# A change to a kernel

A Trainium2 kernel in raw Bass. Each change is traced through the code before it is run; then its result is given, and at the end why.

## The inputs

From the reference program:

~~~python
D_MODEL = 1024
BATCH = 1
SEQ = 512
DEPTH = 1
D_MIX = D_MODEL
D_A = D_MIX // 2
D_B = D_MIX - D_A
N_HEADS_A = 8
HEAD_DIM_A = D_A // N_HEADS_A
N_GROUPS_B = 8
GROUP_DIM_B = D_B // N_GROUPS_B
CHUNK = 128
CONV_WIDTH = 31
D_IN = 2 * D_A + 2 * D_B
D_FF = -(-8 * D_MODEL // (3 * 256)) * 256
N_MOD = 6
EPS = 1e-6
DEPTH_2 = 2
HEAD_DIM = 64
FOX_HEADS = 8
NSA_HEADS = 8
NSA_KV_GROUPS = 2
NSA_GROUP_SIZE = NSA_HEADS // NSA_KV_GROUPS
CMP_BLOCK = 32
CMP_STRIDE = 16
SLC_BLOCK = 64
N_SELECT = 16
WINDOW = 512
Q_BLOCK = 128
POOL_WINDOWS = (2, 4, 8, 16)
POOL_GROUP = D_MODEL // len(POOL_WINDOWS)
FFN_HIDDEN = -(-8 * D_MODEL // (3 * 256)) * 256
RMS_EPS = 1e-6
NEG_INF = -1e30
BIG = 1e30
N_EVEN = (DEPTH_2 + 1) // 2
N_ODD = DEPTH_2 // 2
MIX_WIDTH = (FOX_HEADS + NSA_HEADS) * HEAD_DIM
KV_DIM = NSA_KV_GROUPS * HEAD_DIM
IN_COLS = sum(IN_SIZES)
_drawn_inputs = setup_inputs
def setup_inputs(seed=0):
    out = dict(first_inputs(seed))
    for name, value in second_inputs(seed + 1).items():
        if name != "x":
            out[name + "_2"] = value
    return out
def setup_inputs(seed=0):
    import zlib
    import numpy as np
    out = dict(_drawn_inputs(seed))
    spreads = {}
    factors = {'b_in': 4.644, 'a_ln_g': 4.483, 'a_ln_b': 8.0, 'b_conv_b': 4.27, 'b_gn_b': 6.684}
    for name, (base, spread) in spreads.items():
        noise = np.random.default_rng([zlib.crc32(name.encode()), seed]).standard_normal(out[name].shape)
        drawn = base * np.exp(spread * noise) if base else spread * noise
        out[name] = __import__('jax').numpy.asarray(drawn.astype(out[name].dtype))
    for name, factor in factors.items():
        out[name] = (out[name] * factor).astype(out[name].dtype)
    return out
~~~

## The kernel

This version passes the check below. Parts that the changes do not touch are left out, as marked.

~~~python
from contextlib import ExitStack
import numpy as np
import concourse.bass as bass
from concourse import mybir
F32 = mybir.dt.float32
F32R = mybir.dt.float32r
ALU = mybir.AluOpType
ACT = mybir.ActivationFunctionType
P = 128
S = 512
D = 1024
C = D // P
TC = S // P
DA = D // 2
CA = DA // P
# ... lines 16 to 20 left out
KH = CF // 2
NH = 8
# ... lines 23 to 28 stand in the diff
          ("gn_b", 4), ("conv_b", 4), ("conv_w", 4 * TAPS), ("on_a", 4), ("on_b", 4), ("norm_g2", 64),
          ("pool_s", 8)]
COL = {}
_at = 0
for _n, _w in _SIZES:
# ... lines 34 to 44 stand in the diff
    _b += 0 if _n == "pool" else 4 * G[_n]
    _o += 8 if _n == "pool" else (2 if _n.startswith("ffo") else 4) * G[_n]
def build_program(nc, xT, vec, ada_w, w_in, w_out, ffi, ffo, ln_rows, ws, bs, att_w, att_out, bf, pe, w1, w2,
                  pool_w, f2i, f2o, outT):
    ctx = ExitStack()
    with ctx:
        def sb(name, shape, dt=F32):
            return ctx.enter_context(nc.sbuf_tensor(name, shape, dt))
        def sem(name):
            return ctx.enter_context(nc.semaphore(name))
        RAW = [sb(f"raw{i}", [P, KH * P]) for i in range(4)]
        WH = [sb(f"w_hi{i}", [P, KH * P], F32R) for i in range(2)]
        WL = [sb(f"w_lo{i}", [P, KH * P], F32R) for i in range(2)]
        X = sb("x_res", [P, C, S])
# ... lines 59 to 61 left out
        TMP2 = sb("tmp2", [P, 2, S])
        VEC = sb("vec_sb", [P, NVEC])
        MOD = sb("mod", [P, 64])
        GS = sb("gs", [P, 3, C])
        PG = sb("pool_gs", [P, C])
        CACT = sb("c_act", [P, C])
        IDN = sb("ident", [P, P])
        ONE = sb("ones", [P, P])
        STAT = sb("stat", [P, 16])
        NHALF = sb("nhalf", [P, 4])
        ACC = TMP2[:, 0, :]
# ... lines 73 to 79 stand in the diff
            U = lb("u_act", [P, CA, S])
            V = lb("v_act", [P, CA, S])
            Y = lb("y_pad", [P, CA, S + TAPS - 1])
            SIG = lb("sig", [P, S])
            CV = lb("conv", [P, CA, S])
# ... lines 85 to 88 left out
            YA = lb("ya", [P, CA, S])
            GD = lb("gd", [P, P])
            GSEL = lb("gsel", [P, 2])
            SELG = lb("selg", [GB, CA, P])
            BN = lb("bn", [P, TC, 6])
# ... lines 94 to 99 stand in the diff
            with ExitStack() as sub:
# ... lines 101 to 111 left out
            FB = lb2("fox_bias", [P, 2, 10 * P])
# ... lines 113 to 117 left out
            VF = lb2("vf", [P, S])
            VST = lb2("v_slc_tok", [P, TC, P])
            VWT = lb2("v_win_tok", [P, TC, P])
            FQ = lb2("fq", [P, S])
            FK = lb2("fk", [P, S])
            NQ = lb2("nq", [P, S])
# ... lines 124 to 136 left out
        with ExitStack() as life:
# ... lines 138 to 141 left out
            M = lb3("m_out", [P, C, S])
# ... lines 143 to 148 left out
        ld = [sem(f"raw_loaded{i}") for i in range(4)]
# ... lines 150 to 155 stand in the diff
            "const_ready", "pool_chain", "c_ready", "mod_ready"))
        store_done = sem("store_done")
        wait_held = sem("wait_held")
        x_ready = sem("x_final")
        n_ms = sem("norm_mean_square")
        n_rs = sem("norm_power")
        n_dg = sem("norm_diagonal")
        n_rb = sem("norm_broadcast")
        n_sq = sem("norm_squares")
        n_used = sem("norm_squares_summed")
        n_acc = sem("norm_running_sum")
        n_t = sem("normed_chunk")
# ... lines 168 to 187 stand in the diff
        def split_lo(n, par, s, kc):
            nc.vector.wait_ge(whi, n + 1)
            nc.vector.tensor_tensor(WL[par][:, 0:kc * P], RAW[s][:, 0:kc * P],
                                    WH[par][:, 0:kc * P].bitcast(F32), ALU.subtract).then_inc(wlo, 1)
# ... lines 192 to 204 left out
        def phase_splits(name, eng, step, evac):
            kc, nxt = kc_of(name), follow(name)
# ... lines 207 to 222 left out
        def block(n, par, kc, hi, lo, k0, bank, start, stop, ready=None):
# ... lines 224 to 239 left out
        def pe_down(name, hid_ready):
            with nc.tensor.Fori(0, G[name]) as g:
                for t in range(4):
                    if t % 2 == 0:
                        nc.tensor.wait_ge(ev[t // 2], O0[name] // 2 + g)
# ... lines 245 to 267 stand in the diff
                                    IDN[:, :].rearrange("p (i t) -> p i t", i=1).to_broadcast([P, TC, P]),
                                    STAT[:, 4:8].rearrange("p (i t) -> p i t", t=1).to_broadcast([P, TC, P]),
                                    ALU.mult).then_inc(n_dg, 1)
# ... lines 271 to 282 stand in the diff
                if shift is None:
                    nc.scalar.activation(HH[:, k0 + k, :], TMP[:, k % 2, :], ACT.Copy).then_inc(n_hi, 1)
# ... lines 285 to 287 left out
        def dve_parts(nj_, K, src, gain, k0=0, shift=None):
# ... lines 289 to 321 left out
        def act_m(nj_, name, m, b, done, gain, sqscale=None):
            nc.scalar.wait_ge(mm, done)
            nc.scalar.activation(M[:, bass.ds(m, 1), :], PS[b][:, :].rearrange("p (a s) -> p a s", a=1), ACT.Copy,
                                 scale=gain)
# ... lines 326 to 347 left out
        xs = [sem(f"x_renewed{j}") for j in range(5)]
# ... lines 349 to 368 left out
        j1 = {k: sem("p1_" + k) for k in (
            "vt", "vtc", "bn", "bna", "msv", "rsv", "ln1", "ln", "conv", "gm", "xc", "sq", "var", "v32", "sd", "rc",
            "r8t", "r8", "gb", "gx", "yb", "sp", "ya1", "ya")}
# ... lines 372 to 387 left out
        def _(sp):
# ... lines 389 to 417 stand in the diff
                        sp.wait_ge(wlo, N0[name] + 4 * g + s - 3)
                        load(s, src[bass.ds(base + 4 * g + s, 1), :, :].rearrange("a p n -> (a p) n"), width)
            sp.wait_ge(wlo, 16)
            load(0, w_out[0], C * P)
            for s in range(1, 4):
                sp.wait_ge(raw_used, 61 + s)
                load(s, w_out[s], C * P)
            stream("w_out", w_out, C * P, first=1)
            stream("ffi0", ffi, C * P)
            stream("ffo0", ffo, KH * P)
            stream("att5", att_w, C * P)
# ... lines 429 to 432 left out
            for s in range(4):
# ... lines 434 to 440 stand in the diff
            for k in range(C):
                sp.wait_ge(xs[4], k + 1)
                sp.dma_start(outT[:, k, :], X[:, k, :]).then_inc(store_done, 16)
            sp.wait_ge(store_done, 16 * C)
        @blk.gpsimd
        def _(pool):
            cnt = [0]
            def chain(ins):
                cnt[0] += 1
                ins.then_inc(pool_chain, 1)
                pool.wait_ge(pool_chain, cnt[0])
# ... lines 452 to 461 left out
            chain(pool.memset(SELG[:, :, :], 0.0))
            sg = SELG[:, :, :].rearrange("g c (h d) -> g c h d", h=2)
# ... lines 464 to 480 stand in the diff
            chain(pool.memset(W2B[:, :, :], 0.0))
# ... lines 482 to 498 left out
            chain(pool.memset(GTS[:, :, :, :], 1.0))
# ... lines 500 to 505 stand in the diff
                    for i in range(TC):
                        pool.wait_ge(a6["fb"], 8 * it + 4 * half + i + 1)
                        pool.sem_inc(wait_held, 1)
                        dst = FB[:, half, foff(i) + i * P:foff(i) + (i + 1) * P]
                        pool.affine_select(out=dst, in_=dst, compare_op=ALU.is_ge, fill=NEG, base=0,
                                           pattern=[[-1, P]], channel_multiplier=1).then_inc(a6["fbm"], 1)
            for r, q in (("r1", "q1"), ("r2", "q2")):
                pool_rsqrt(nj[r])
                if q == "q2":
                    for w in range(4):
                        chain(pool.iota(PINV[:, w, :], pattern=[[1, S]], base=1, channel_multiplier=0,
                                        allow_small_or_imprecise_dtypes=True))
# ... lines 518 to 548 stand in the diff
                if i >= 2:
                    pe_.wait_ge(j1["vtc"], i - 1)
# ... lines 551 to 560 stand in the diff
            for c in range(CA):
                pe_.wait_ge(j1["sq"], c + 1)
                for i in range(TC):
# ... lines 564 to 569 stand in the diff
                if c >= 2:
# ... lines 571 to 582 left out
            for c in range(CA):
# ... lines 584 to 593 stand in the diff
                    if t == 0:
# ... lines 595 to 607 stand in the diff
                block(N0[name] + 4 * g + t, t % 2, C, HH, HL, 0, PS[t % 2], True, True, ready)
            lin("att5", 0, 0, nj["q0"].lo)
# ... lines 610 to 645 left out
            with pe_.Fori(0, 4) as it:
# ... lines 647 to 680 left out
                def pv(x):
# ... lines 682 to 684 left out
                    bank = PS[6] if kind == "fox" else PS[7]
                    dst = bank[q, i * P:(i + 1) * P]
                    if kind == "cmp":
                        m = pe_.matmul(dst, VCT[:, q], PT[0:NCMP, x % 3, 0:P], start=True, stop=False,
                                       skip_group_check=True)
# ... lines 690 to 716 left out
            with pe_.Fori(0, G["att_out"]) as g:
                for t in range(4):
                    if t == 0:
# ... lines 720 to 737 stand in the diff
                    pe_.wait_ge(ev[mo], O0["pool"] // 2 + gr)
                    for k in range(2):
                        m = pe_.matmul(PS[mo][:, :], RAW[gr][:, (2 * mo + k) * P:(2 * mo + k + 1) * P],
                                       PIN[:, 2 * gr + k, :], start=(k == 0), stop=(k == 1))
# ... lines 742 to 767 stand in the diff
                b, c = n % 2, n // 2
# ... lines 769 to 773 left out
                elif n < 12:
# ... lines 775 to 780 stand in the diff
            for c in range(CA):
# ... lines 782 to 784 left out
                act.activation(TMP[:, c % 2, :], CV[:, c, :], ACT.Square).then_inc(j1["sq"], 1)
            act.wait_ge(j1["v32"], 1)
# ... lines 787 to 799 stand in the diff
            act_parts(nj["n2"], C, shift=lambda k: MOD[:, 24 + k:25 + k])
# ... lines 801 to 807 stand in the diff
                bank, b = PS[t % 2], t % 2
                if (g, t) == (0, 0):
                    act.wait_ge(ld_att, 16 * 7)
                    act.activation(LX, bank[0:NH, :], ACT.Identity, bias=BF[:, 0:1]).then_inc(ev[b], 1)
                    act.wait_ge(a5["abs"], 1)
                    act.activation(LE, LA, ACT.Exp, scale=-1.0).then_inc(a5["ex"], 1)
# ... lines 814 to 878 left out
            def evac6(g, t):
                act.wait_ge(mm, N0["att6"] + 4 * g + t + 1)
                bank, b = PS[t % 2], t % 2
                dst = (FQ, FK, VF, NQ)[t]
# ... lines 883 to 886 left out
            def m_phase(name, r, norm_col):
# ... lines 888 to 891 left out
                else:
                    phase_splits(name, act, act_step, lambda g, t: act_m(
# ... lines 894 to 935 stand in the diff
                c, k = taps[done[0]]
# ... lines 937 to 939 left out
                else:
                    dve.wait_ge(j1["conv"], done[0])
                    ins = dve.scalar_tensor_tensor(CV[:, c, :], Y[:, c, k:k + S], w, CV[:, c, :], ALU.mult, ALU.add)
                ins.then_inc(j1["conv"], 1)
# ... lines 944 to 950 stand in the diff
                    c = n // 2
                    dve.wait_ge(ev[1], c + 2)
                    dve.wait_ge(mm, n)
                    dve.scalar_tensor_tensor(Y[:, c, TAPS - 1:], PS[0][:, :], vcol("b_in", n - 1), SIG[:, :],
# ... lines 955 to 972 stand in the diff
            for i in range(TC):
# ... lines 974 to 976 left out
            dve.tensor_scalar(STAT[:, 8:12], MV[:, :, 1], EPS, None, ALU.add).then_inc(j1["msv"], 1)
# ... lines 978 to 982 left out
            for i in range(TC):
                dve.scalar_tensor_tensor(VT[:, i, :], VT[:, i, :], MV[:, i, 0:1], LNR[:, 0, :], ALU.subtract,
                                         ALU.mult).then_inc(j1["ln1"], 1)
            for i in range(TC):
                dve.wait_ge(j1["ln1"], i + 1)
                dve.scalar_tensor_tensor(VT[:, i, :], VT[:, i, :], STAT[:, 12 + i:13 + i], LNR[:, 1, :], ALU.mult,
                                         ALU.add).then_inc(j1["ln"], 1)
            dve.wait_ge(j1["var"], CA)
# ... lines 991 to 996 stand in the diff
            for c in range(CA):
                dve.wait_ge(j1["sp"], c + 1)
                dve.tensor_tensor(YA[:, c, :].rearrange("p (i t) -> p i t", i=TC),
                                  PS[2 + c % 2][:, :].rearrange("p (i t) -> p i t", i=TC),
                                  BS[:, c:c + 1, :].to_broadcast([P, TC, P]), ALU.add).then_inc(j1["ya1"], 1)
                dve.wait_ge(j1["ya1"], c + 1)
                dve.tensor_tensor(YA[:, c, :], YA[:, c, :], U[:, c, :], ALU.mult).then_inc(j1["ya"], 1)
# ... lines 1004 to 1018 stand in the diff
            dve.wait_ge(ff[0]["hid_lo"], CF)
# ... lines 1020 to 1026 stand in the diff
                    dve.wait_ge(xs[0], k - 1)
                dve.scalar_tensor_tensor(TMP[:, k % 2, :], X[:, k, :], GS[:, 2, k:k + 1], RB[:, :], ALU.mult,
# ... lines 1029 to 1035 stand in the diff
                done_n = N0["att5"] + 4 * g + t + 1
                if (g, t) == (0, 0):
                    dve.wait_ge(ev[0], O0["att5"] // 2 + 1)
                    dve.scalar_tensor_tensor(LA, LX, -1.0, LX, ALU.mult, ALU.max).then_inc(a5["abs"], 1)
# ... lines 1040 to 1044 left out
                elif t in (2, 3) and g == 0:
# ... lines 1046 to 1048 left out
                    src = PS[t % 2][:, :].rearrange("p (n j) -> p n j", j=16)
# ... lines 1050 to 1125 left out
            def m_phase(name, r):
                dve_clear_acc(nj[r])
                if name.startswith("ffo"):
                    phase_splits(name, dve, dve_step, lambda g, t: dve_m(nj[r], name, 2 * g + t // 2, t // 2, g) if t % 2 else None)
# ... lines 1130 to 1146 stand in the diff
            dve.reciprocal(PINV[:, :, 0:16], PINV[:, :, 0:16]).then_inc(p10["inv"], 1)
            for w in range(4):
                dve.memset(PINV[:, w, 16:S], 0.5 ** (w + 1)).then_inc(p10["inv"], 1)
            for k in range(C):
                dve.scalar_tensor_tensor(PUT[:, k, :], X[:, k, :], vcol("norm_g2", 32 + k), RB[:, :], ALU.mult,
                                         ALU.mult).then_inc(p10["u"], 1)
            for k in range(C):
# ... lines 1154 to 1164 left out
                dve.tensor_tensor(PTM[:, k % 2, :], PTM[:, k % 2, :], PINV[:, k // 2, :], ALU.mult).then_inc(p10["e"], 1)
# ... lines 1166 to 1168 left out
            for o in range(C):
# ... lines 1170 to 1184 stand in the diff
    return w.reshape(k // P, P, m // P, P).transpose(2, 1, 0, 3).reshape(m // P, P, k)
# ... lines 1186 to 1189 left out
def _layout(a):
# ... lines 1191 to 1213 left out
    ow = np.concatenate([ow[:512], ow[512:].reshape(2, 4, DH, D).transpose(1, 0, 2, 3).reshape(512, D)])
# ... lines 1215 to 1221 stand in the diff
        "att_out": _blocks(ow), "bf": a["fox_b_f_2"][0].reshape(NH, 1), "pe": a["nsa_cmp_pe_2"][0].transpose(2, 0, 1),
# ... lines 1223 to 1240 left out
~~~

## The check

Each version is built for the chip and then run in the instruction-level simulator with its race detector on. The run must end, and the outputs must be finite and agree with the reference within bounds. A version can fail by a data race, a semaphore race, a deadlock, NaN or inf, wrong values, a read of memory that it has not written, or a refusal by the build. The simulator fills memory that was never written with NaN and refuses most reads of bytes that still belong to an earlier tile.

## Change 1, to the kernel above

~~~diff
--- before.py
+++ after.py
@@ -23,6 +23,7 @@
 DH = 64
 NCMP = (S // 16) - 1
 CMPB = 32
+DVE_TAPS = 8
 EPS = 1e-6
 NEG = -1e30
 _SIZES = [("c", 8), ("ada_b", 64), ("norm1", 8), ("norm2", 8), ("normf", 8), ("b_in", 16), ("gn_g", 4),
@@ -34,11 +35,15 @@
     COL[_n] = _at
     _at += _w
 NVEC = _at
-R_ADA, R_P1 = 0, 4
+ADA_N = 8
+ADA_A = 2 * C
+ADA_B = (ADA_N - 2) * C
+R_P1 = ADA_A // 4
+EXTRA = [0, 0, ADA_B // 2 - 8, ADA_B // 2 - 8]
 G = {"w_out": 2, "ffi0": 11, "ffo0": 4, "att5": 2, "att6": 4, "att_out": 2, "ffi1": 11, "ffo1": 4,
      "pool": 1, "ffi2": 11, "ffo2": 4}
 ROUND, N0, O0 = {}, {}, {}
-_r, _b, _o = R_P1 + 16, 16, 2 + 16
+_r, _b, _o = R_P1 + 8, 16, 2 + 16
 for _n in ("w_out", "ffi0", "ffo0", "att5", "att6", "att_out", "ffi1", "ffo1", "pool", "ffi2", "ffo2"):
     ROUND[_n], N0[_n], O0[_n] = _r, _b, _o
     _r += G[_n]
@@ -73,7 +78,7 @@
         DG = TMP2[:, 1, :]
         LX, LA, LE, NG = TMP[0:NH, 0, :], TMP[0:NH, 1, :], TMP2[0:NH, 0, :], TMP2[0:3 * NH, 1, :]
         PS = [ctx.enter_context(nc.psum_tensor(f"bank{i}", [P, S], F32)) for i in range(8)]
-        NS, RB, ADA = PS[6], PS[7], PS[5]
+        NS, RB = PS[6], PS[7]
         with ExitStack() as life:
             def lb(name, shape, dt=F32):
                 return life.enter_context(nc.sbuf_tensor(name, shape, dt))
@@ -94,6 +99,7 @@
             MV = lb("mv", [P, TC, 2])
             R32 = lb("r32", [P, 3, 32])
             R8 = lb("r8", [GB, S])
+            AAC = lb("ada_acc", [P, ADA_N, D])
         with ExitStack() as life:
             def lb2(name, shape, dt=F32):
                 return life.enter_context(nc.sbuf_tensor(name, shape, dt))
@@ -150,6 +156,9 @@
         whi, wlo, mm = sem("w_hi_ready"), sem("w_lo_ready"), sem("block_multiplied")
         ev = [sem(f"bank{i}_evacuated") for i in range(2)]
         raw_used = sem("raw_block_used")
+        ada_used = sem("ada_block_added")
+        ada_mul = sem("ada_block_multiplied")
+        ada_sum = sem("ada_vector_summed")
         ld_x, ld_vec, ld_ln, ld_ws, ld_bs, ld_att = (sem(n) for n in (
             "x_loaded", "vec_loaded", "ln_loaded", "ws_loaded", "bs_loaded", "att_const_loaded"))
         const_ready, pool_chain, c_ready, mod_ready = (sem(n) for n in (
@@ -168,20 +177,21 @@
         n_hi = sem("normed_chunk_hi")
         n_lo = sem("normed_chunk_lo")
         class Norm:
-            def __init__(self, count, at):
+            def __init__(self, count, at, n_acc_):
                 self.count = count
                 self.sq, self.used, self.acc, self.t, self.hi, self.lo = at
-        kinds = (("n1", C, C, 0, C, C, C), ("na", CA, CA, 0, CA, CA, CA), ("nb", CA, CA, 0, CA, CA, CA),
-                 ("n2", C, 1, C + 1, C, C, C), ("nf", C, 1, C + 1, C, 0, 0), ("q0", C, C, 0, C, C, C),
-                 ("r1", 0, 1, C + 1, C, 0, 0), ("q1", C, C, 0, C, C, C), ("r2", 0, 1, C + 1, C, 0, 0),
-                 ("q2", C, C, 0, 0, 0, 0), ("r3", 0, 1, C + 1, C, 0, 0), ("q3", C, C, 0, C, C, C),
+                self.acc_end = at[2] + n_acc_
+        kinds = (("n1", C, 1, C - 1, C, C, C), ("na", CA, 1, CA - 1, CA, CA, CA), ("nb", CA, 1, CA - 1, CA, CA, CA),
+                 ("n2", C, 1, C + 1, C, C, C), ("nf", C, 1, C + 1, C, 0, 0), ("q0", C, 1, C - 1, C, C, C),
+                 ("r1", 0, 1, C + 1, C, 0, 0), ("q1", C, 1, C - 1, C, C, C), ("r2", 0, 1, C + 1, C, 0, 0),
+                 ("q2", C, 1, C - 1, 0, 0, 0), ("r3", 0, 1, C + 1, C, 0, 0), ("q3", C, 1, C - 1, C, C, C),
                  ("r4", 0, 1, C + 1, C, 0, 0))
         nj, at = {}, [0] * 6
         for q, (k, *counts) in enumerate(kinds):
-            nj[k] = Norm(q + 1, at)
+            nj[k] = Norm(q + 1, at, counts[2])
             at = [a + b for a, b in zip(at, counts)]
-        def split_hi(n, par, s, kc, rnd, first=False):
-            nc.scalar.wait_ge(ld[s], 16 * (rnd + 1))
+        def split_hi(n, par, s, kc, rnd, first=False, p1=False):
+            nc.scalar.wait_ge(ld[s], 16 * (rnd + 1 + (0 if p1 else EXTRA[s])))
             if not first:
                 nc.scalar.wait_ge(mm, n - 1)
             nc.scalar.activation(WH[par][:, 0:kc * P], RAW[s][:, 0:kc * P], ACT.Copy).then_inc(whi, 1)
@@ -245,23 +255,16 @@
                     nc.tensor.wait_ge(hid_ready, KH * (t % 2 + 1))
                     block(N0[name] + 4 * g + t, t % 2, KH, FH, FL, KH * (t % 2), PS[t // 2],
                           t % 2 == 0, t % 2 == 1)
-        def pe_sum_direct(nj_, K, ring):
-            for k in range(K):
-                nc.tensor.wait_ge(n_sq, nj_.sq + k + 1)
-                for i in range(TC):
-                    m = nc.tensor.matmul(NS[:, i:i + 1], ring[:, k % 2, i * P:(i + 1) * P], ONE[:, 0:1],
-                                         start=(k == 0 and i == 0), stop=(k == K - 1), skip_group_check=True)
-                m.then_inc(n_used, 1)
-        def pe_sum_acc(nj_, K):
-            nc.tensor.wait_ge(n_acc, nj_.acc + K + 1)
+        def pe_sum(nj_):
+            nc.tensor.wait_ge(n_acc, nj_.acc_end)
             for i in range(TC):
                 m = nc.tensor.matmul(NS[:, i:i + 1], ACC[:, i * P:(i + 1) * P], ONE[:, 0:1], start=True, stop=True)
             m.then_inc(n_used, 1)
         def pe_bcast(nj_):
             nc.tensor.wait_ge(n_dg, nj_.count)
             nc.tensor.matmul(RB[:, :], ONE[:, :], DG, start=True, stop=True).then_inc(n_rb, 1)
-        def dve_diag(nj_, used, width):
-            nc.vector.wait_ge(n_used, nj_.used + used)
+        def dve_diag(nj_, width):
+            nc.vector.wait_ge(n_used, nj_.used + 1)
             nc.vector.tensor_scalar(STAT[:, 0:4], NS[:, 0:4], 1.0 / width, EPS, ALU.mult, ALU.add).then_inc(n_ms, 1)
             nc.vector.wait_ge(n_rs, nj_.count)
             nc.vector.tensor_tensor(DG.rearrange("p (i t) -> p i t", i=TC),
@@ -271,12 +274,21 @@
         def pool_rsqrt(nj_):
             nc.gpsimd.wait_ge(n_ms, nj_.count)
             nc.gpsimd.tensor_tensor(STAT[:, 4:8], STAT[:, 0:4], NHALF[:, 0:4], ALU.pow).then_inc(n_rs, 1)
-        def act_squares(nj_, K, src, ready, ring):
+        def sq_p1(k):
+            return (U if k < CA else V)[:, k % CA, :]
+        def sq_m(k):
+            return M[:, k, :]
+        def act_squares(nj_, K, src, ready, dst):
             for k in range(K):
                 ready(k)
-                if k >= 2:
-                    nc.scalar.wait_ge(n_used, nj_.used + k - 1)
-                nc.scalar.activation(ring[:, k % 2, :], src(k), ACT.Square).then_inc(n_sq, 1)
+                nc.scalar.activation(dst(k), src(k), ACT.Square).then_inc(n_sq, 1)
+        def pool_sum(nj_, K, sq):
+            nc.gpsimd.wait_ge(n_sq, nj_.sq + 1)
+            for k in range(1, K):
+                nc.gpsimd.wait_ge(n_sq, nj_.sq + k + 1)
+                if k > 1:
+                    nc.gpsimd.wait_ge(n_acc, nj_.acc + k - 1)
+                nc.gpsimd.tensor_tensor(ACC, sq(k), sq(0) if k == 1 else ACC, ALU.add).then_inc(n_acc, 1)
         def act_parts(nj_, K, k0=0, shift=None):
             for k in range(K):
                 nc.scalar.wait_ge(n_t, nj_.t + k + 1)
@@ -389,29 +401,39 @@
             sp.dma_start(VEC[:, :], vec).then_inc(ld_vec, 16)
             def load(s, src, width):
                 sp.dma_start(RAW[s][:, 0:width], src).then_inc(ld[s], 16)
+            def ada_block(i):
+                return ada_w[bass.ds(i, 1), :, :].rearrange("a p n -> (a p) n")
             for s in range(4):
-                load(s, ada_w[s], C * P)
+                load(s, ada_w[s], D)
             sp.dma_start(X[:, :, :], xT).then_inc(ld_x, 16)
             with sp.Fori(1, 4) as r:
                 for s in range(4):
                     sp.wait_ge(raw_used, 4 * (r - 1) + s + 1)
-                    load(s, ada_w[bass.ds(4 * r + s, 1), :, :].rearrange("a p n -> (a p) n"), C * P)
-            sp.wait_ge(raw_used, 13)
-            load(0, w_in[0], C * P)
-            for s in range(1, 4):
-                sp.wait_ge(raw_used, 13 + s)
-                load(s, ada_w[15 + s], C * P)
+                    load(s, ada_block(4 * r + s), D)
+            for s in range(4):
+                sp.wait_ge(raw_used, ADA_A - 3 + s)
+                load(s, w_in[s] if s < 2 else ada_w[ADA_A + s - 2], D)
+            with sp.Fori(0, 7) as q:
+                for t in range(2):
+                    sp.wait_ge(wlo, 2 * q + t + 1)
+                    load(t, w_in[bass.ds(2 * q + t + 2, 1), :, :].rearrange("a p n -> (a p) n"), D)
+                    for i in range(3 * t, 3 * t + 3):
+                        sp.wait_ge(ada_used, 6 * q + i + 1)
+                        load(2 + i % 2, ada_block(6 * q + i + ADA_A + 2), D)
+            for t in range(2):
+                sp.wait_ge(wlo, 15 + t)
+                load(t, w_out[t], C * P)
+                for i in range(ADA_B - 4 + 3 * t, min(ADA_B - 1 + 3 * t, ADA_B)):
+                    sp.wait_ge(ada_used, i - 1)
+                    load(2 + i % 2, ada_w[ADA_A + i], D)
             sp.dma_start(LNR[:, :, :], ln_rows.rearrange("(o a) n -> o a n", o=1).to_broadcast([P, 2, DA])).then_inc(ld_ln, 16)
             sp.dma_start(WS[:, :, :], ws).then_inc(ld_ws, 16)
             for h in range(HA):
                 half = h % 2
                 sp.dma_start(BS[64 * half:64 * half + 64, h // 2, :], bs[h:h + 1, :].to_broadcast([64, P])).then_inc(ld_bs, 16)
-            with sp.Fori(1, 16) as st:
-                sp.wait_ge(wlo, st)
-                load(0, w_in[bass.ds(st, 1), :, :].rearrange("a p n -> (a p) n"), C * P)
-                for s in range(1, 4):
-                    sp.wait_ge(raw_used, 3 * st + 13 + s)
-                    load(s, ada_w[bass.ds(3 * st + 15 + s, 1), :, :].rearrange("a p n -> (a p) n"), C * P)
+            for s in range(2, 4):
+                sp.wait_ge(ada_used, ADA_B - 3 + s)
+                load(s, w_out[s], C * P)
             def stream(name, src, width, base=0, first=0):
                 with sp.Fori(first, G[name]) as g:
                     for s in range(4):
@@ -434,7 +456,7 @@
                 sp.wait_ge(wlo, N0["ffi2"] - 3 + s)
                 load(s, pool_w[s], 4 * P)
             for s in range(4):
-                sp.wait_ge(raw_used, 64 + s + 1)
+                sp.wait_ge(raw_used, ADA_A + s + 1)
                 load(s, f2i[44 + s], C * P)
             stream("ffi2", f2i, C * P, base=44, first=1)
             stream("ffo2", f2o, KH * P, base=16)
@@ -464,17 +486,28 @@
             chain(pool.affine_select(out=sg, in_=sg, compare_op=ALU.not_equal, fill=1.0, base=0,
                                      pattern=[[-2, CA], [-1, 2], [0, 64]], channel_multiplier=1))
             chain(pool.memset(Y[:, :, 0:TAPS - 1], 0.0))
+            chain(pool.memset(AAC[:, 2:, :], 0.0))
             pool.memset(ONE[:, :], 1.0).then_inc(const_ready, 1)
             for b in range(2):
                 pool.sem_inc(ev[b], 1)
+            pool_sum(nj["n1"], C, sq_p1)
+            pool_rsqrt(nj["n1"])
+            with pool.Fori(0, ADA_N - 2) as j:
+                acc = AAC[:, bass.ds(2 + j, 1), :].rearrange("p a n -> p (a n)")
+                for k in range(C):
+                    pool.wait_ge(ada_mul, 8 * j + k + 1)
+                    if k:
+                        pool.wait_ge(ada_used, 8 * j + k)
+                    pool.sem_inc(wait_held, 1)
+                    pool.tensor_tensor(acc, RAW[2 + k % 2][:, 0:D], acc, ALU.add).then_inc(ada_used, 1)
             pool.wait_ge(ld_ws, 16)
             pool.affine_select(out=WS[:, :, :], in_=WS[:, :, :], compare_op=ALU.is_ge, fill=0.0, base=0,
                                pattern=[[0, HA], [1, P]], channel_multiplier=-1).then_inc(const_ready, 1)
-            pool_rsqrt(nj["n1"])
             pool.wait_ge(j1["msv"], 1)
             pool.tensor_tensor(STAT[:, 12:16], STAT[:, 8:12], NHALF[:, :], ALU.pow).then_inc(j1["rsv"], 1)
-            pool_rsqrt(nj["na"])
-            pool_rsqrt(nj["nb"])
+            for q, sq in (("na", sq_p1), ("nb", lambda k: sq_p1(CA + k))):
+                pool_sum(nj[q], CA, sq)
+                pool_rsqrt(nj[q])
             pool_rsqrt(nj["n2"])
             pool_rsqrt(nj["nf"])
             chain(pool.memset(W1B[:, :, :, :], 0.0))
@@ -500,6 +533,7 @@
             for h in range(NH):
                 chain(pool.memset(SL[:, h:h + 1], 2.0 ** -(h + 1)))
             pool.nop().then_inc(const_ready, 1) if False else pool.memset(STAT[:, 15:16], 0.0).then_inc(const_ready, 1)
+            pool_sum(nj["q0"], C, sq_m)
             pool_rsqrt(nj["q0"])
             with pool.Fori(0, 4) as it:
                 for half in range(2):
@@ -518,31 +552,29 @@
                     for w in range(4):
                         chain(pool.tensor_scalar(PINV[:, w, :], PINV[:, w, :], float(2 ** (w + 1)), None, ALU.min))
                     pool.memset(PCS[:, :, 0:16], 0.0).then_inc(p10["z"], 1)
+                pool_sum(nj[q], C, sq_m)
                 pool_rsqrt(nj[q])
             pool_rsqrt(nj["r3"])
+            pool_sum(nj["q3"], C, sq_m)
             pool_rsqrt(nj["q3"])
             pool_rsqrt(nj["r4"])
         @blk.tensor
         def _(pe_):
-            def ada(s, col, rnd):
-                pe_.wait_ge(ld[s], 16 * (rnd + 1))
+            def ada_sums(j, bank, sem_, count):
+                pe_.wait_ge(sem_, count)
                 for k in range(C):
-                    m = pe_.matmul(ADA[:, bass.ds(col, 1)], RAW[s][:, k * P:(k + 1) * P], CACT[:, k:k + 1],
-                                   start=(k == 0), stop=(k == C - 1))
-                m.then_inc(raw_used, 1)
+                    m = pe_.matmul(bank[:, C * j + k:C * j + k + 1], AAC[:, j, k * P:(k + 1) * P], ONE[:, 0:1],
+                                   start=True, stop=True)
+                m.then_inc(ada_sum, 1)
             pe_.wait_ge(const_ready, 1)
-            pe_sum_direct(nj["n1"], C, TMP2)
-            pe_.wait_ge(c_ready, 1)
-            with pe_.Fori(0, 4) as r:
-                for s in range(4):
-                    ada(s, 4 * r + s, r)
+            pe_sum(nj["n1"])
+            for j in range(2):
+                ada_sums(j, PS[5], raw_used, C * (j + 1))
             pe_bcast(nj["n1"])
             with pe_.Fori(0, 4) as g:
                 for t in range(4):
                     pe_.wait_ge(ev[t % 2], 2 * g + t // 2 + 1)
                     block(4 * g + t, t % 2, C, HH, HL, 0, PS[t % 2], True, True, nj["n1"].lo if t == 0 else None)
-                    for s in range(1, 4):
-                        ada(s, 12 * g + 3 * t + 15 + s, 4 * g + t + 4)
             pe_.wait_ge(ev[0], 7)
             pe_.wait_ge(ev[1], 7)
             for i in range(TC):
@@ -551,10 +583,11 @@
                 for c in range(CA):
                     m = pe_.transpose(PS[2 + i % 2][:, c * P:(c + 1) * P], V[:, c, i * P:(i + 1) * P], IDN[:, :])
                 m.then_inc(j1["vt"], 1)
+            pe_.wait_ge(ev[0], 9)
+            for j in range(2, 6):
+                ada_sums(j, PS[0], ada_used, C * (j - 1))
             for c in range(CA):
                 pe_.wait_ge(j1["conv"], TAPS * (c + 1))
-                if c == 0:
-                    pe_.wait_ge(mod_ready, 4)
                 if c >= 2:
                     pe_.wait_ge(j1["xc"], c - 1)
                 pe_.matmul(PS[4 + c % 2][:, :], GD[:, :], CV[:, c, :], start=True, stop=True).then_inc(j1["gm"], 1)
@@ -564,6 +597,8 @@
                     m = pe_.matmul(NS[:, 8 * i + 2 * c:8 * i + 2 * c + 2], TMP[:, c % 2, i * P:(i + 1) * P],
                                    GSEL[:, :], start=True, stop=True)
                 m.then_inc(j1["var"], 1)
+            for j in range(6, ADA_N):
+                ada_sums(j, PS[0], ada_used, C * (j - 1))
             pe_.wait_ge(const_ready, 2)
             pe_.wait_ge(j1["ln"], TC)
             for c in range(CA):
@@ -584,10 +619,11 @@
                 if c >= 2:
                     pe_.wait_ge(j1["gx"], c - 1)
                 pe_.matmul(PS[4 + c % 2][:, :], SELG[:, c, :], R8[:, :], start=True, stop=True).then_inc(j1["gb"], 1)
-            pe_sum_direct(nj["na"], CA, TMP2)
+            pe_sum(nj["na"])
             pe_bcast(nj["na"])
-            pe_sum_direct(nj["nb"], CA, TMP2)
+            pe_sum(nj["nb"])
             pe_bcast(nj["nb"])
+            pe_.wait_ge(mod_ready, 4)
             with pe_.Fori(0, G["w_out"]) as g:
                 for t in range(4):
                     pe_.wait_ge(ev[t % 2], O0["w_out"] // 2 + 2 * g + t // 2)
@@ -595,13 +631,13 @@
                         pe_.wait_ge(n_lo, nj["na"].lo + CA)
                         pe_.wait_ge(n_lo, nj["nb"].lo + CA)
                     block(N0["w_out"] + 4 * g + t, t % 2, C, HH, HL, 0, PS[t % 2], True, True)
-            pe_sum_acc(nj["n2"], C)
+            pe_sum(nj["n2"])
             pe_bcast(nj["n2"])
             pe_phase("ffi0", HH, HL, nj["n2"].lo)
             pe_down("ffo0", ff[0]["hid_lo"])
-            pe_sum_acc(nj["nf"], C)
+            pe_sum(nj["nf"])
             pe_bcast(nj["nf"])
-            pe_sum_direct(nj["q0"], C, TMP2)
+            pe_sum(nj["q0"])
             pe_bcast(nj["q0"])
             def lin(name, g, t, ready=None):
                 pe_.wait_ge(ev[t % 2], O0[name] // 2 + 2 * g + t // 2)
@@ -720,18 +756,18 @@
                         pe_.wait_ge(a6["ol"], 8)
                     pe_.wait_ge(ev[t % 2], O0["att_out"] // 2 + 2 * g + t // 2)
                     block(N0["att_out"] + 4 * g + t, t % 2, C, AH, AL, 0, PS[t % 2], True, True)
-            pe_sum_acc(nj["r1"], C)
+            pe_sum(nj["r1"])
             pe_bcast(nj["r1"])
-            pe_sum_direct(nj["q1"], C, TMP2)
+            pe_sum(nj["q1"])
             pe_bcast(nj["q1"])
             pe_phase("ffi1", HH, HL, nj["q1"].lo)
             pe_down("ffo1", ff[1]["hid_lo"])
-            pe_sum_acc(nj["r2"], C)
+            pe_sum(nj["r2"])
             pe_bcast(nj["r2"])
-            pe_sum_direct(nj["q2"], C, TMP2)
+            pe_sum(nj["q2"])
             pe_bcast(nj["q2"])
             for gr in range(4):
-                pe_.wait_ge(ld[gr], 16 * (ROUND["pool"] + 1))
+                pe_.wait_ge(ld[gr], 16 * (ROUND["pool"] + 1 + EXTRA[gr]))
                 pe_.wait_ge(p10["in"], 2 * gr + 2)
                 for mo in range(2):
                     o = 2 * gr + mo
@@ -742,26 +778,26 @@
                     if mo == 0:
                         m.then_inc(p10["d"], 1)
                 m.then_inc(raw_used, 1)
-            pe_sum_acc(nj["r3"], C)
+            pe_sum(nj["r3"])
             pe_bcast(nj["r3"])
-            pe_sum_direct(nj["q3"], C, TMP2)
+            pe_sum(nj["q3"])
             pe_bcast(nj["q3"])
             pe_phase("ffi2", HH, HL, nj["q3"].lo)
             pe_down("ffo2", ff[2]["hid_lo"])
-            pe_sum_acc(nj["r4"], C)
+            pe_sum(nj["r4"])
             pe_bcast(nj["r4"])
         @blk.scalar
         def _(act):
             act.wait_ge(ld_vec, 16)
             act.activation(CACT[:, :], VEC[:, COL["c"]:COL["c"] + C], ACT.Silu).then_inc(c_ready, 1)
             act.wait_ge(ld_x, 16)
-            act_squares(nj["n1"], C, lambda k: X[:, k, :], lambda k: None, TMP2)
-            split_hi(0, 0, 0, C, R_P1, first=True)
+            act_squares(nj["n1"], C, lambda k: X[:, k, :], lambda k: None, sq_p1)
+            split_hi(0, 0, 0, C, R_P1, first=True, p1=True)
+            split_hi(1, 1, 1, C, R_P1, first=True, p1=True)
             act_parts(nj["n1"], C, shift=lambda k: MOD[:, k:k + 1])
-            split_hi(1, 1, 0, C, R_P1 + 1, first=True)
             for n in range(16):
                 if n < 14:
-                    split_hi(n + 2, n % 2, 0, C, R_P1 + n + 2)
+                    split_hi(n + 2, n % 2, n % 2, C, R_P1 + (n + 2) // 2, p1=True)
                 else:
                     split_hi(n + 2, n % 2, n - 14, C, ROUND["w_out"])
                 act.wait_ge(mm, n + 1)
@@ -775,6 +811,10 @@
                     act.activation(V[:, n - 8, :], PS[b][:, :], ACT.Gelu, bias=vcol("b_in", n)).then_inc(ev[b], 1)
                 else:
                     act.activation(U[:, n - 12, :], PS[b][:, :], ACT.Gelu, bias=vcol("b_in", n)).then_inc(ev[b], 1)
+                for i in range(3 * n, 3 * n + 3):
+                    act.wait_ge(ld[2 + i % 2], 16 * (R_P1 + i // 2 + 1))
+                    act.activation(RAW[2 + i % 2][:, 0:D], RAW[2 + i % 2][:, 0:D], ACT.Copy,
+                                   scale=CACT[:, i % C:i % C + 1]).then_inc(ada_mul, 1)
             for i in range(TC):
                 act.wait_ge(j1["vt"], i + 1)
                 act.activation(VT[:, i, :], PS[2 + i % 2][:, :], ACT.Copy).then_inc(j1["vtc"], 1)
@@ -787,13 +827,13 @@
             act.activation(R32[:, 1, :], R32[:, 0, :], ACT.Sqrt).then_inc(j1["sd"], 1)
             act.wait_ge(j1["r8t"], 1)
             act.activation(R8[:, :], RB[0:GB, :], ACT.Copy).then_inc(j1["r8"], 1)
-            act_squares(nj["na"], CA, lambda k: YA[:, k, :], lambda k: act.wait_ge(j1["ya"], k + 1), TMP2)
+            act_squares(nj["na"], CA, lambda k: YA[:, k, :], lambda k: act.wait_ge(j1["ya"], k + 1), sq_p1)
             act_parts(nj["na"], CA)
             for c in range(CA):
                 act.wait_ge(j1["gx"], c + 1)
                 act.activation(CV[:, c, :], CV[:, c, :], ACT.Silu, bias=vcol("gn_b", c),
                                scale=vcol("gn_g", c)).then_inc(j1["yb"], 1)
-            act_squares(nj["nb"], CA, lambda k: CV[:, k, :], lambda k: act.wait_ge(j1["yb"], k + 1), TMP2)
+            act_squares(nj["nb"], CA, lambda k: CV[:, k, :], lambda k: act.wait_ge(j1["yb"], k + 1), lambda k: sq_p1(CA + k))
             act_parts(nj["nb"], CA, k0=CA)
             phase_splits("w_out", act, act_step,
                          lambda g, t: act_gated(nj["n2"], "w_out", 4 * g + t, t % 2, 2 * g + t // 2))
@@ -801,7 +841,7 @@
             phase_splits("ffi0", act, act_step, lambda g, t: act_ffi("ffi0", ff[0], g, t))
             phase_splits("ffo0", act, act_step,
                          lambda g, t: act_gated(nj["nf"], "ffo0", 2 * g + t // 2, t // 2, g) if t % 2 else None)
-            act_squares(nj["q0"], C, lambda k: X[:, k, :], lambda k: act.wait_ge(xs[0], k + 1), TMP2)
+            act_squares(nj["q0"], C, lambda k: X[:, k, :], lambda k: act.wait_ge(xs[0], k + 1), sq_m)
             act_parts(nj["q0"], C)
             def evac5(g, t):
                 act.wait_ge(mm, N0["att5"] + 4 * g + t + 1)
@@ -894,42 +934,52 @@
                         nj[r], name, 4 * g + t, t % 2, N0[name] + 4 * g + t + 1,
                         VEC[:, bass.ds(COL["norm_g2"] + norm_col + 4 * g + t, 1)]))
             m_phase("att_out", "r1", 8)
-            act_squares(nj["q1"], C, lambda k: X[:, k, :], lambda k: act.wait_ge(xs[1], k + 1), TMP2)
+            act_squares(nj["q1"], C, lambda k: X[:, k, :], lambda k: act.wait_ge(xs[1], k + 1), sq_m)
             act_parts(nj["q1"], C)
             phase_splits("ffi1", act, act_step, lambda g, t: act_ffi("ffi1", ff[1], g, t))
             m_phase("ffo1", "r2", 24)
-            act_squares(nj["q2"], C, lambda k: X[:, k, :], lambda k: act.wait_ge(xs[2], k + 1), TMP2)
+            act_squares(nj["q2"], C, lambda k: X[:, k, :], lambda k: act.wait_ge(xs[2], k + 1), sq_m)
             for o in range(C):
                 gr, mo = divmod(o, 2)
                 if mo == 0:
                     act.wait_ge(p10["d"], gr + 1)
                 else:
-                    act.wait_ge(raw_used, 64 + gr + 1)
+                    act.wait_ge(raw_used, ADA_A + gr + 1)
                 act.activation(M[:, o, :], PS[mo][:, :], ACT.Copy, scale=PG[:, o:o + 1])
                 act.wait_ge(n_acc, nj["r3"].acc + o)
                 act.activation(TMP[:, mo, :], PS[mo][:, :], ACT.Square, scale=vcol("pool_s", o)).then_inc(ev[mo], 1)
             split_hi(N0["ffi2"], 0, 0, C, ROUND["ffi2"])
             split_hi(N0["ffi2"] + 1, 1, 1, C, ROUND["ffi2"])
-            act_squares(nj["q3"], C, lambda k: X[:, k, :], lambda k: act.wait_ge(xs[3], k + 1), TMP2)
+            act_squares(nj["q3"], C, lambda k: X[:, k, :], lambda k: act.wait_ge(xs[3], k + 1), sq_m)
             act_parts(nj["q3"], C)
             phase_splits("ffi2", act, act_step, lambda g, t: act_ffi("ffi2", ff[2], g, t))
             m_phase("ffo2", "r4", 56)
         @blk.vector
         def _(dve):
-            dve.wait_ge(const_ready, 1)
-            dve_diag(nj["n1"], C, D)
-            dve.wait_ge(ld_vec, 16)
-            dve.wait_ge(raw_used, 16)
-            dve.tensor_tensor(MOD[:, 0:16], ADA[:, 0:16], VEC[:, COL["ada_b"]:COL["ada_b"] + 16], ALU.add).then_inc(mod_ready, 1)
+            dve.memset(AAC[:, 0:2, :], 0.0).then_inc(mod_ready, 1)
             dve.wait_ge(mod_ready, 1)
+            dve.wait_ge(c_ready, 1)
+            for i in range(ADA_A):
+                dve.wait_ge(ld[i % 4], 16 * (i // 4 + 1))
+                if i:
+                    dve.wait_ge(raw_used, i)
+                j, k = divmod(i, C)
+                dve.scalar_tensor_tensor(AAC[:, j, :], RAW[i % 4][:, 0:D], CACT[:, k:k + 1], AAC[:, j, :], ALU.mult,
+                                         ALU.add).then_inc(raw_used, 1)
+                if i == ADA_A - 4:
+                    dve.wait_ge(const_ready, 1)
+                    dve_diag(nj["n1"], D)
+            split_lo(0, 0, 0, C)
+            split_lo(1, 1, 1, C)
+            dve.wait_ge(ada_sum, 2)
+            dve.tensor_tensor(MOD[:, 0:16], PS[5][:, 0:16], VEC[:, COL["ada_b"]:COL["ada_b"] + 16], ALU.add).then_inc(mod_ready, 1)
+            dve.wait_ge(mod_ready, 2)
             def gain(slot, scale0, norm):
                 return dve.scalar_tensor_tensor(GS[:, slot, :], MOD[:, scale0:scale0 + C], 1.0,
                                                 VEC[:, COL[norm]:COL[norm] + C], ALU.add, ALU.mult)
             gain(0, 8, "norm1").then_inc(mod_ready, 1)
-            dve.wait_ge(mod_ready, 2)
+            dve.wait_ge(mod_ready, 3)
             dve_parts(nj["n1"], C, lambda k: X[:, k, :], lambda k: GS[:, 0, k:k + 1], shift=lambda k: MOD[:, k:k + 1])
-            split_lo(0, 0, 0, C)
-            split_lo(1, 1, 0, C)
             taps = [(c, k) for c in range(CA) for k in range(TAPS)]
             done = [0]
             def tap():
@@ -944,7 +994,7 @@
                 done[0] += 1
             for n in range(16):
                 if n < 14:
-                    split_lo(n + 2, n % 2, 0, C)
+                    split_lo(n + 2, n % 2, n % 2, C)
                 else:
                     split_lo(n + 2, n % 2, n - 14, C)
                 if n < 8 and n % 2:
@@ -955,18 +1005,11 @@
                                              ALU.add, ALU.mult).then_inc(ev[0], 1)
                     dve.wait_ge(ev[0], c + 2)
                 if n >= 1:
-                    for _ in range(9 if n > 1 else 6):
+                    for _ in range(DVE_TAPS):
                         if done[0] < len(taps) and (n >= 7 or taps[done[0]][0] <= (n - 1) // 2):
                             tap()
             while done[0] < len(taps):
                 tap()
-            dve.wait_ge(raw_used, 64)
-            dve.tensor_tensor(MOD[:, 16:64], ADA[:, 16:64], VEC[:, COL["ada_b"] + 16:COL["ada_b"] + 64], ALU.add).then_inc(mod_ready, 1)
-            dve.tensor_tensor(PG[:, :], VEC[:, COL["pool_s"]:COL["pool_s"] + C],
-                              VEC[:, COL["norm_g2"] + 40:COL["norm_g2"] + 48], ALU.mult).then_inc(mod_ready, 1)
-            dve.wait_ge(mod_ready, 3)
-            gain(1, 32, "norm2").then_inc(mod_ready, 1)
-            gain(2, 56, "normf").then_inc(mod_ready, 1)
             for i in range(TC):
                 dve.wait_ge(j1["vtc"], i + 1)
                 dve.bn_stats(BN[:, i, :], VT[:, i, :]).then_inc(j1["bn"], 1)
@@ -991,6 +1034,13 @@
             dve.tensor_scalar(R32[:, 0, :], NS[:, 0:32], EPS, None, ALU.add).then_inc(j1["v32"], 1)
             dve.wait_ge(j1["sd"], 1)
             dve.reciprocal(R32[:, 2, :], R32[:, 1, :]).then_inc(j1["rc"], 1)
+            dve.wait_ge(ada_sum, ADA_N)
+            dve.tensor_tensor(MOD[:, 16:64], PS[0][:, 16:64], VEC[:, COL["ada_b"] + 16:COL["ada_b"] + 64], ALU.add).then_inc(mod_ready, 1)
+            dve.tensor_tensor(PG[:, :], VEC[:, COL["pool_s"]:COL["pool_s"] + C],
+                              VEC[:, COL["norm_g2"] + 40:COL["norm_g2"] + 48], ALU.mult).then_inc(mod_ready, 1)
+            dve.wait_ge(mod_ready, 5)
+            gain(1, 32, "norm2").then_inc(mod_ready, 1)
+            gain(2, 56, "normf").then_inc(mod_ready, 1)
             dve.wait_ge(ld_bs, 16 * HA)
             dve.wait_ge(ev[0], 9)
             dve.wait_ge(ev[1], 9)
@@ -1004,15 +1054,15 @@
             for c in range(CA):
                 dve.wait_ge(j1["gb"], c + 1)
                 dve.tensor_tensor(CV[:, c, :], CV[:, c, :], PS[4 + c % 2][:, :], ALU.mult).then_inc(j1["gx"], 1)
-            dve_diag(nj["na"], CA, DA)
+            dve_diag(nj["na"], DA)
             dve_parts(nj["na"], CA, lambda k: YA[:, k, :], lambda k: vcol("on_a", k))
-            dve_diag(nj["nb"], CA, DA)
+            dve_diag(nj["nb"], DA)
             dve_parts(nj["nb"], CA, lambda k: CV[:, k, :], lambda k: vcol("on_b", k), k0=CA)
             dve_clear_acc(nj["n2"])
-            dve.wait_ge(mod_ready, 6)
+            dve.wait_ge(mod_ready, 7)
             phase_splits("w_out", dve, dve_step, lambda g, t: dve_gated(
                 nj["n2"], "w_out", (4 * g + t, N0["w_out"] + 4 * g + t + 1), t % 2, 16))
-            dve_diag(nj["n2"], 1, D)
+            dve_diag(nj["n2"], D)
             dve_parts(nj["n2"], C, lambda k: X[:, k, :], lambda k: GS[:, 1, k:k + 1],
                       shift=lambda k: MOD[:, 24 + k:25 + k])
             phase_splits("ffi0", dve, dve_step, lambda g, t: dve_ffi("ffi0", ff[0], g, t))
@@ -1020,7 +1070,7 @@
             dve_clear_acc(nj["nf"])
             phase_splits("ffo0", dve, dve_step, lambda g, t: dve_gated(
                 nj["nf"], "ffo0", (2 * g + t // 2, N0["ffo0"] + 4 * g + t + 1), t // 2, 40) if t % 2 else None)
-            dve_diag(nj["nf"], 1, D)
+            dve_diag(nj["nf"], D)
             dve.wait_ge(n_rb, nj["nf"].count)
             for k in range(C):
                 if k >= 2:
@@ -1029,7 +1079,7 @@
                                          ALU.mult).then_inc(n_t, 1)
                 dve.wait_ge(n_t, nj["nf"].t + k + 1)
                 dve.tensor_scalar(X[:, k, :], TMP[:, k % 2, :], MOD[:, 48 + k:49 + k], None, ALU.add).then_inc(xs[0], 1)
-            dve_diag(nj["q0"], C, D)
+            dve_diag(nj["q0"], D)
             dve.wait_ge(xs[0], C)
             dve_parts(nj["q0"], C, lambda k: X[:, k, :], lambda k: vcol("norm_g2", k))
             def evac5(g, t):
@@ -1130,17 +1180,17 @@
                 else:
                     phase_splits(name, dve, dve_step, lambda g, t: dve_m(nj[r], name, 4 * g + t, t % 2, 2 * g + t // 2))
             m_phase("att_out", "r1")
-            dve_diag(nj["r1"], 1, D)
+            dve_diag(nj["r1"], D)
             dve_add_normed(nj["r1"], xs[1])
-            dve_diag(nj["q1"], C, D)
+            dve_diag(nj["q1"], D)
             dve.wait_ge(xs[1], C)
             dve_parts(nj["q1"], C, lambda k: X[:, k, :], lambda k: vcol("norm_g2", 16 + k))
             phase_splits("ffi1", dve, dve_step, lambda g, t: dve_ffi("ffi1", ff[1], g, t))
             dve.wait_ge(ff[1]["hid_lo"], CF)
             m_phase("ffo1", "r2")
-            dve_diag(nj["r2"], 1, D)
+            dve_diag(nj["r2"], D)
             dve_add_normed(nj["r2"], xs[2])
-            dve_diag(nj["q2"], C, D)
+            dve_diag(nj["q2"], D)
             dve.wait_ge(xs[2], C)
             dve.wait_ge(n_rb, nj["q2"].count)
             dve.wait_ge(p10["z"], 1)
@@ -1170,15 +1220,15 @@
                 dve_m(nj["r3"], "pool", o, o % 2, o // 2)
             split_lo(N0["ffi2"], 0, 0, C)
             split_lo(N0["ffi2"] + 1, 1, 1, C)
-            dve_diag(nj["r3"], 1, D)
+            dve_diag(nj["r3"], D)
             dve_add_normed(nj["r3"], xs[3])
-            dve_diag(nj["q3"], C, D)
+            dve_diag(nj["q3"], D)
             dve.wait_ge(xs[3], C)
             dve_parts(nj["q3"], C, lambda k: X[:, k, :], lambda k: vcol("norm_g2", 48 + k))
             phase_splits("ffi2", dve, dve_step, lambda g, t: dve_ffi("ffi2", ff[2], g, t))
             dve.wait_ge(ff[2]["hid_lo"], CF)
             m_phase("ffo2", "r4")
-            dve_diag(nj["r4"], 1, D)
+            dve_diag(nj["r4"], D)
             dve_add_normed(nj["r4"], xs[4])
 def _blocks(w):
     k, m = w.shape
@@ -1215,7 +1265,8 @@
     pw = a["pool_w_2"][0].reshape(4, 2, P, 2, P).transpose(0, 2, 3, 1, 4).reshape(4, P, 4 * P)
     out = {
         "xT": a["x"][0].T.reshape(C, P, S).transpose(1, 0, 2), "vec": vec,
-        "ada_w": np.concatenate([_blocks(a["ada_w"][0]), _blocks(a["ada_f_w"])]),
+        "ada_w": np.concatenate([a["ada_w"][0], a["ada_f_w"]], axis=1).reshape(C, P, ADA_N, D).transpose(
+            2, 0, 1, 3).reshape(ADA_N * C, P, D),
         "w_in": np.concatenate(order), "w_out": _blocks(a["w_out"][0]), "ffi": gu(f[:CF], f[CF:]),
         "ffo": _down(a["w_ffn_out"][0]), "ln_rows": np.stack([a["a_ln_g"][0], a["a_ln_b"][0]]),
         "ws": a["a_spatial_w"][0].transpose(2, 0, 1), "bs": a["a_spatial_b"][0], "att_w": att,
~~~

### Trace

1. Hunks in order.
- Constants: `ADA_N = 8`, `ADA_A = 16`, `ADA_B = 48`, `R_P1 = 4`, `EXTRA = [0, 0, 16, 16]`, `_r = 12`.
- Buffers: `AAC`, 8 x 1024 fp32 per partition, is new; the name `ADA` for `PS[5]` goes.
- Semaphores: `ada_used`, `ada_mul` and `ada_sum` are new.
- Norms: squares go to `U`, `V` or `M`; Pool adds them into `ACC`; PE does one `pe_sum`.
- `sp`: new loads for `ada_w`, `w_in` and `w_out`; the threshold before `f2i` becomes `ADA_A + s + 1`.
- Pool: `AAC` memset, sums, and 48 additions.
- PE: `ada_sums` in `PS[5]` and `PS[0]`, and `mod_ready` 4 before `w_out`.
- Scalar: `w_in` in slots 0 and 1, and 48 in-place scalings in slots 2 and 3.
- Vector: 16 accumulations raise `raw_used`; `MOD` work is moved; taps become 8.
- Host: `ada_w` is laid out as 64 blocks of `[P, D]`.

2. Do the first loads match their users? Slot s gets `ada_w[s]`, then three more for r = 1..3. For r = 1, s = 0 the wait is `raw_used` 1; for r = 3, s = 3 it is 12. Vector block i waits for `16 * (i // 4 + 1)` and then increments `raw_used`, so each slot is read before it is refilled. The fifth load waits for `ADA_A - 3 + s`, which is 13 to 16. Vector alone supplies all 16 counts, and `dve_diag` at i = 12 needs squares, Pool and PE only. These waits can be met.

3. Slots 0 and 1: the fifth load brings `w_in[0]` and `w_in[1]`. The loop over q brings `2q + t + 2`: blocks 2 and 3 first, 8 and 9 at q = 3, 14 and 15 at q = 6. Its waits are `wlo` 1 and 2, then 7 and 8, then 13 and 14. `split_hi(n + 2, ...)` uses round `4 + (n + 2) // 2`; block 15 uses round 11, the twelfth load. The next load is `w_out[t]` after `wlo` 15 or 16, the thirteenth, which matches `ROUND["w_out"] = 12`.

4. Slots 2 and 3: 48 blocks follow the first four loads of each slot. Block 2 waits for `ada_used` 1 and block 43 for 42. The tail is 44, 45, 46 for t = 0, then 47, with waits 43 to 46. Scalar block 0 waits for `ld[2]` 80, the fifth load; block 47 waits for `16 * 28` on `ld[3]`. Pool adds block 8j + k after `ada_mul` reaches that number plus one. The reload therefore follows both the scaling and the addition. Slot 2 finally waits for `ada_used` 47 and slot 3 for 48 before `w_out`, the twenty-ninth load of each. Round 12 plus 16 agrees.

5. What now follows on `sp`? The new lines already load all four `w_out` blocks. The hunk starting at old line 389 covers 29 lines, ending at 417. The next starts at old line 434. The offset is 12 before the first, it adds 10, and the next begins at 456, offset 22. No line between them is changed. Old lines 420 to 424 hence remain:
`sp.wait_ge(wlo, 16)`, `load(0, w_out[0], C * P)`, `for s in range(1, 4):`, `sp.wait_ge(raw_used, 61 + s)`, `load(s, w_out[s], C * P)`.

6. Can the retained wait be met? With s = 1 it asks for `raw_used` 62. The removed PE `ada` supplied 64 increments; its replacement on Vector supplies 16. The only other printed producer is the pool layer, `m.then_inc(raw_used, 1)` for gr = 0..3, taking it to 20. The new waits `ADA_A + gr + 1` agree with 17 to 20. Nothing takes it to 62. The queue stops at that wait before `stream("w_out", ..., first=1)`.

7. Does the stopped queue stop the rest? `w_out` blocks 0 to 3 are present through the new loads, but blocks 4 to 7 come from the stream behind the wait. Slot 1's second-round split waits for `16 * (13 + 1) = 224` on `ld[1]`, whose thirteenth load leaves it at 208. Scalar cannot split the block, PE cannot multiply it, and the final stores behind `sp` never issue. The run cannot end.

8. Is there an earlier fault in the retained `load(0, w_out[0], C * P)`? It writes `RAW[0]` after `wlo` 16, while `w_out` block 0 is consumed by `split_lo(16, ...)`, which brings `wlo` to 17. The preceding `ada_used` 48 proves Scalar's block-16 split is past, because its last scaling is in loop n = 15 after `split_hi(16, ...)` on a strict FIFO queue. It does not prove Vector's read: Scalar n = 15 needs `mm` 16, hence `split_lo(15)` only. So Vector's read and this DMA have no printed order. That is a data race on identical bytes. Pool needs 48 additions of 1024 elements, and the Trainium skill's GPSIMD page puts a two-input operation near 2.6 cycles per element, about 2.2 us each, so Vector's read probably lies earlier in time. A detector that follows semaphore order could still report it before the hang.

9. Remaining places, briefly. PE's `ada_sums` into `PS[0]` waits for `ev[0]` 9: one initial count plus eight evacuations. Columns 16:64 are read after `ada_sum` 8, and `pe_.wait_ge(mod_ready, 4)` holds `w_out` until that read. The `mod_ready` counts run 1 memset, 2 first `MOD`, 3 gain, 4 and 5 the later pair, 6 and 7 gains; the waits fit. `AAC[:, 2:, :]` is zeroed in a chained memset before Pool adds. Pool's operands are all SBUF. The `AAC` space total cannot be formed from the printed lines.

10. Weighing: the wait for `raw_used` 62 has at most 20 increments and fails on every schedule. The unordered reload of `RAW[0]` is the rival, since it issues just before that wait, but its report depends on how the detector judges the pair. The forecast is a hang, with a data race second.

Verdict before the run: it deadlocks (chance of passing: 2 in 100).

### Result

The version failed with a data race.

~~~text
RaceCondition: Single-core race (core 0)
WRITE(raw0) without proper synchronization with prior op READ(raw0) which is DVE instruction #162, but this WRITE is only synchronized with DVE instructions through #153. The current op is SDMA packets on HWDGE queue of SP (qSPDynamicHW) engines 0,1,2,3,4,5,6,7,8,9,10,11,12,13,14,15 (#96 on engine 0).
Prior Instruction I-5346 : DVE TensorTensor wait:S[w_hi_ready]>=17 out=[dt.float32r@w_lo0_set:[[1408, 128], [1, 1024]]] in=[dt.float32@raw0_set:[[1408, 128], [1, 1024]], dt.float32@w_hi0_set:[[1408, 128], [1, 1024]]] op=AluOpType.subtract  update:S[w_lo_ready]++1
Current Instruction I-233 :  SP DMACopy wait:S[w_lo_ready]>=16 out=[dt.float32@raw0_set:[[1408, 128], [1, 1024]]] in=[dt.float32@in_w_out_set:[[1024, 128], [1, 1024]]] queue=qSPDynamicHW mode=Copy oob_is_err=True cce_op=AluOpType.bypass single_packet=False ant_dge_precooked=True  update:S[raw_loaded0]+=16
~~~

## Trying a fix

Step 8 found this race: I-233 is the retained `load(0, w_out[0], C * P)` after `wlo` 16, and I-5346 is `split_lo(16, ...)`, DVE #162, beyond the synchronized #153. The retained block of step 5 duplicates earlier loads, so all five lines must go.

~~~diff
--- before.py
+++ after.py
@@ -440,9 +440,4 @@
                         sp.wait_ge(wlo, N0[name] + 4 * g + s - 3)
                         load(s, src[bass.ds(base + 4 * g + s, 1), :, :].rearrange("a p n -> (a p) n"), width)
-            sp.wait_ge(wlo, 16)
-            load(0, w_out[0], C * P)
-            for s in range(1, 4):
-                sp.wait_ge(raw_used, 61 + s)
-                load(s, w_out[s], C * P)
             stream("w_out", w_out, C * P, first=1)
             stream("ffi0", ffi, C * P)
~~~

The duplicate write disappears, and so does the wait for `raw_used` 62. Slots 0 and 1 then hold 13 loads before the stream, slots 2 and 3 hold 29, matching `ROUND["w_out"]` and `EXTRA`. The stream starts at `wlo` 17, after the last read of block 16. The remaining risk is a fault hidden behind this one, most likely the squares in `M`, whose space may be shared with buffers in left-out lines. Chance of passing: 79 in 100.

The patched version passed the check.

The pass confirms that nothing needs the five deleted lines and that neither the race nor a hang remains; the patched version was not run on a chip. The patch cures the fault: the second write of `RAW[0]` is gone, and so is the wait for `raw_used` 62. It gives up no overlap and no part of the change. The forecast's remark on the space of `M` guessed at left-out lines; the check found no fault there.

## Why change 1 failed

A load may overwrite a slot whose last reader is a compute instruction, as here, only after a wait, an explicit drain or a barrier that covers that reader. In the first kernel slot 0 carried every `w_in` block, so `wlo` 16 meant that its last reader, block 15, was done.

On a chip this overlap would put the same `w_out[0]` bytes over themselves, so values are probably unharmed by it. The leftover wait for `raw_used` would still harm the run: a hang there follows from the code; not run.

The trace in hindsight. Step 10 went wrong. Step 8 had the exact pair and called it a data race. Step 10 then put the hang first because it "fails on every schedule" and because the race's "report depends on how the detector judges the pair". It let the judgement of a missing order rest on doubt about the detector.

The printed code showed otherwise. The missing order does not vary with timing: neither `wlo` 16 nor `ada_used` 48 covers `split_lo(16)`. On `sp`, `load(0, w_out[0], C * P)` also stands before the first wait for `raw_used` 62, so the unordered write is met before the queue stops. Step 8's remark that Vector's read is probably earlier is about time and supplies no order.

The deciding counts of steps 6 and 7 hold. The hang they found is a second fault, and the patched version lacks it because the repair deletes that wait too.

To carry over. When a change moves loads to other slots, recount each remaining wait before a load of the same slot against the increment of that slot's last reader; an unordered write issued before a wait that can never be met may be reported first, however early the reader probably finishes.
